# A change to a kernel

A Trainium2 kernel in Tile. Each change is traced through the code before it is run; then its result is given, and at the end why.

## The inputs

From the reference program:

~~~python
D_MODEL = 1024
BATCH = 1
SEQ = 512
DEPTH = 1
PLE_DIM = 256
ROPE_THETA = 10000.0
RMS_EPS = 1e-6
BLOCK = 128
SWA_WINDOW = 128
A_HEADS = 8
A_KV_HEADS = 2
A_HEAD_DIM = 64
A_WIDTH = A_HEADS * A_HEAD_DIM
B_HEADS = 8
Q_LORA = 256
KV_LORA = 128
NOPE_DIM = 64
ROPE_DIM = 32
V_DIM = 64
B_WIDTH = B_HEADS * V_DIM
SPLIT_SIZES = (A_HEADS * A_HEAD_DIM,
               A_KV_HEADS * A_HEAD_DIM,
               A_KV_HEADS * A_HEAD_DIM,
               Q_LORA,
               KV_LORA,
               ROPE_DIM,
               2 * D_MODEL)
IN_COLS = 768 + 416 + 2 * D_MODEL
D_FF = 2816
CONV_W = 3
kernel_name = "hybrid_swa_mla_gated_block"
_drawn_inputs = setup_inputs
def setup_inputs(seed: int = 0) -> dict:
    key = jax.random.key(seed)
    ks = jax.random.split(key, 24)
    f32 = jnp.float32
    def w(k, shape, fan_in):
        return jax.random.normal(k, shape, f32) * (fan_in ** -0.5)
    def gain(k, dim):
        return 1.0 + 0.02 * jax.random.normal(k, (DEPTH, dim), f32)
    x = jax.random.normal(ks[0], (BATCH, SEQ, D_MODEL), f32)
    p = jax.random.normal(ks[1], (DEPTH, BATCH, SEQ, PLE_DIM), f32)
    start = jax.random.randint(ks[2], (BATCH, 1), 0, 1024, dtype=jnp.int32)
    positions = (start + jnp.arange(SEQ, dtype=jnp.int32)[None, :]).astype(jnp.int32)
    return {
        "x": x,
        "p": p,
        "positions": positions,
        "attn_pre_norm": gain(ks[3], D_MODEL),
        "attn_post_norm": gain(ks[4], D_MODEL),
        "w_in": w(ks[5], (DEPTH, D_MODEL, IN_COLS), D_MODEL),
        "b_gate": 0.01 * jax.random.normal(ks[6], (DEPTH, 2 * D_MODEL), f32),
        "sinks": 0.5 * jax.random.normal(ks[7], (DEPTH, A_HEADS), f32),
        "q_a_norm": gain(ks[8], Q_LORA),
        "w_uq": w(ks[9], (DEPTH, Q_LORA, B_HEADS * (NOPE_DIM + ROPE_DIM)), Q_LORA),
        "kv_a_norm": gain(ks[10], KV_LORA),
        "w_ukv": w(ks[11], (DEPTH, KV_LORA, B_HEADS * (NOPE_DIM + V_DIM)), KV_LORA),
        "w_branch_a": w(ks[12], (DEPTH, A_WIDTH, D_MODEL), A_WIDTH),
        "w_branch_b": w(ks[13], (DEPTH, B_WIDTH, D_MODEL), B_WIDTH),
        "w_out": w(ks[14], (DEPTH, D_MODEL, D_MODEL), D_MODEL),
        "mlp_pre_norm": gain(ks[15], D_MODEL),
        "mlp_post_norm": gain(ks[16], D_MODEL),
        "w_up": w(ks[17], (DEPTH, D_MODEL, 2 * D_FF), D_MODEL),
        "conv_w": w(ks[18], (DEPTH, CONV_W, 2 * D_FF), CONV_W),
        "conv_b": 0.01 * jax.random.normal(ks[19], (DEPTH, 2 * D_FF), f32),
        "w_down": w(ks[20], (DEPTH, D_FF, D_MODEL), D_FF),
        "ple_norm": gain(ks[21], D_MODEL),
        "w_ple_gate": w(ks[22], (DEPTH, D_MODEL, D_MODEL), D_MODEL),
        "w_ple": w(ks[23], (DEPTH, PLE_DIM, D_MODEL), PLE_DIM),
    }
def setup_inputs(seed=0):
    import zlib
    import numpy as np
    out = dict(_drawn_inputs(seed))
    spreads = {}
    factors = {'attn_post_norm': 3.654,
     'b_gate': 8.0,
     'sinks': 38.096,
     'q_a_norm': 5.739,
     'kv_a_norm': 3.113,
     'mlp_pre_norm': 3.58,
     'mlp_post_norm': 18.268,
     'conv_b': 7.261,
     'ple_norm': 64.0}
    for name, (base, spread) in spreads.items():
        noise = np.random.default_rng([zlib.crc32(name.encode()), seed]).standard_normal(out[name].shape)
        drawn = base * np.exp(spread * noise) if base else spread * noise
        out[name] = __import__('jax').numpy.asarray(drawn.astype(out[name].dtype))
    for name, factor in factors.items():
        out[name] = (out[name] * factor).astype(out[name].dtype)
    return out
~~~

## The kernel

This version passes the check below. Parts that the changes do not touch are left out, as marked.

~~~python
from contextlib import ExitStack
import numpy as np
import concourse.bass as bass
import concourse.tile as tile
from concourse import mybir
F32 = mybir.dt.float32
F32R = mybir.dt.float32r
I32 = mybir.dt.int32
AF = mybir.ActivationFunctionType
ALU = mybir.AluOpType
PSUM = bass.MemoryType.PSUM
P = 128
S = 512
NB = 4
D = 1024
DFF = 2816
NPAIR = DFF // P
EPS = 1e-6
NEG = -1e30
TWO_PI = 2.0 * np.pi
C1 = float(np.float32(6.28125))
C2 = float(np.float32(TWO_PI - 6.28125))
C3 = float(np.float32(TWO_PI - 6.28125 - float(np.float32(TWO_PI - 6.28125))))
MAGIC = 12582912.0
PP_ATT, PP_QA, PP_KVA, PP_BG, PP_W0, PP_W1, PP_W2, PP_CB = 0, 8, 10, 11, 27, 71, 115, 159
# ... lines 26 to 28 left out
def hybrid_kernel(ctx, tc, T):
    nc = tc.nc
    act, dve, pool = nc.scalar, nc.vector, nc.gpsimd
    order = mybir.DependencyInfo(mybir.DependencyClass.NoSync, mybir.DependencyReason.DATA)
    class pe:
        last = {}
        @staticmethod
        def chain(out, ins):
            key = out.tensor.name
            if key in pe.last:
                tc.add_manual_dep(ins.ins, pe.last[key], order, reason="psum order")
            pe.last[key] = ins.ins.name
# ... lines 41 to 44 left out
        def transpose(out, *a):
            pe.chain(out, nc.tensor.transpose(out, *a))
    def opened(**kw):
        cm = tc.tile_pool(reuse_waits="tile", **kw)
        p = cm.__enter__()
        return p, lambda: cm.__exit__(None, None, None)
    def f32(ap):
        return ap.bitcast(F32)
    def split(hi, lo, src):
        act.activation(hi, src, AF.Copy)
        dve.tensor_tensor(lo, src, f32(hi), ALU.subtract)
    def mm3(out, lh, ll, rh, rl, start, stop):
# ... lines 57 to 62 stand in the diff
    mhalf = cpool.tile([P, 8], F32, name="mhalf")
    sm = cpool
    def small(name, w=4, bufs=4):
# ... lines 66 to 71 stand in the diff
        pool.tensor_tensor(out, v[:, :w], mhalf[:, :w], ALU.pow)
    xp, close_xp = opened(name="xp", bufs=1, side="right")
    cqp, close_cqp = opened(name="cqp", bufs=1, side="right")
    yp, close_yp = opened(name="yp", bufs=1, side="right")
    kvp, close_kvp = opened(name="kvp", bufs=1, side="right")
    sp, close_sp = opened(name="sp", bufs=1, side="right")
    qkp, close_qkp = opened(name="qkp", bufs=1, side="left")
    ca, close_ca = opened(name="ca", bufs=1, side="left")
# ... lines 80 to 92 stand in the diff
            for i in range(parts):
                u = slice(i * w, (i + 1) * w)
                dve.tensor_copy(hi[:, u], raw[:, u])
# ... lines 96 to 102 stand in the diff
    xnat = kvp.tile([P, NB, D], F32, name="xnat", tag="ga")
    cst = ca.tile([P, CS_N - CS_ONE], F32, name="cst")
    co = lambda a, b: cst[:, a - CS_ONE:b - CS_ONE]
    ones = co(CS_ONE, CS_SWA)
    mswa = co(CS_SWA, CS_CAU)
    mcau = co(CS_CAU, CS_INV)
# ... lines 109 to 118 stand in the diff
            b = slice(n * P, (n + 1) * P)
            mm3(ps[n][:, :width], xh[:, k, b], xl[:, k, b], hi[:, w], lo[:, w], k == 0, k == 7)
    for k in range(8):
        nc.sync.dma_start(xraw[:, k, :], T["xT"][k])
        g = pp[:, PP_ATT + k:PP_ATT + k + 1]
        act.activation(xh[:, k, :], xraw[:, k, :], AF.Copy, scale=g)
        dve.scalar_tensor_tensor(xl[:, k, :], xraw[:, k, :], g, f32(xh[:, k, :]), ALU.mult, ALU.subtract)
        if k % 2 == 0:
            hi, lo = chunk(T["wC"][k // 2], 768, 2 if k == 0 else 1)
        proj(psC, hi, lo, k, k % 2, 384)
    nc.sync.dma_start(posi, T["pos"])
    nc.sync.dma_start(cst, T["cst"][:, P:])
    nc.sync.dma_start(ident, T["cst"][:, :P])
    for n in range(NB):
        nc.sync.dma_start(xnat[:, n, :], T["x"][n * P:(n + 1) * P, :])
    nc.sync.dma_start(sink, T["sinks"].partition_broadcast(P))
    ssx = cpool.tile([P, NB], F32, name="ssx")
    rstd = cpool.tile([P, NB], F32, name="rstd")
    for n in range(NB):
        act.activation(xnat[:, n, :], xnat[:, n, :], AF.Square, accum_out=ssx[:, n:n + 1])
    rsqrt(rstd, ssx, 1.0 / D, NB)
    posf = cpool.tile([P, NB], F32, name="posf")
    dve.tensor_copy(posf, posi)
    c1t = ca.tile([P, NB, 32], F32, name="c1t")
    s2t = ca.tile([P, NB, 2, 32], F32, name="s2t")
    c1r = ca.tile([P, NB, 32], F32, name="c1r")
    s2r = ca.tile([P, NB, 2, 32], F32, name="s2r")
    ang = c1t
    tmp = c1r
    for n in range(NB):
        dve.tensor_scalar(ang[:, n, :], inv, posf[:, n:n + 1], None, ALU.mult)
    dve.tensor_scalar(tmp, ang, float(1.0 / TWO_PI), MAGIC, ALU.mult, ALU.add)
    dve.tensor_scalar(tmp, tmp, -MAGIC, None, ALU.add)
    for c in (C1, C2, C3):
        dve.scalar_tensor_tensor(ang, tmp, -c, ang, ALU.mult, ALU.add)
    dve.tensor_scalar(ang, ang, float(np.float32(np.pi)), float(-np.float32(np.pi)), ALU.min, ALU.max)
    act.activation(s2t[:, :, 1, :], ang, AF.Sin)
    act.activation(tmp, ang, AF.Abs)
    dve.tensor_scalar(tmp, tmp, -1.0, float(np.pi / 2), ALU.mult, ALU.add)
    act.activation(c1t, tmp, AF.Sin)
    dve.tensor_scalar(s2t[:, :, 0, :], s2t[:, :, 1, :], -1.0, None, ALU.mult)
    act.activation(small("warm", 1), mhalf[:, :1], AF.Exp)
    rb = rstd.unsqueeze(2)
    dve.tensor_tensor(c1r, c1t, rb.to_broadcast([P, NB, 32]), ALU.mult)
    for hf in range(2):
        dve.tensor_tensor(s2r[:, :, hf, :], s2t[:, :, hf, :], rb.to_broadcast([P, NB, 32]), ALU.mult)
    def rope(src, h, w, c, s2, a, b):
        dve.tensor_tensor(a, src, c.unsqueeze(1).unsqueeze(1).to_broadcast([P, h, 2, w]), ALU.mult)
# ... lines 167 to 176 stand in the diff
        qn, b = stage[:, n, :], work("qb")
        v4 = lambda t: t[:, :512].rearrange("p (h s w) -> p h s w", h=8, s=2)
        rope(v4(psA[n]), 8, 32, c1r[:, n, :], s2r[:, n, :, :], v4(qn), v4(b))
        pool.tensor_tensor(qn, qn, b[:, :512], ALU.add)
        return qn
    def q_tr(n, qn, ptile):
        pt = ptile("qt")
        for i in range(4):
            pe.transpose(pt[:, i * P:(i + 1) * P], qn[:, i * P:(i + 1) * P], ident)
        pv = pt.rearrange("p (i t) -> p i t", i=4)
        b = slice(n * P, (n + 1) * P)
        act.activation(St[0:64, 0:4, b], pv[0:64], AF.Copy)
        act.activation(St[64:128, 4:8, b], pv[64:128], AF.Copy)
        dve.tensor_tensor(St[64:128, 0:4, b], pv[0:64], f32(St[0:64, 0:4, b]), ALU.subtract)
        dve.tensor_tensor(St[0:64, 4:8, b], pv[64:128], f32(St[64:128, 4:8, b]), ALU.subtract)
    khl = kvp.tile([P, 2, 2, S], F32R, name="khl", tag="kva")
    vhl = kvp.tile([P, 2, NB, P], F32R, name="vhl", tag="kvb")
    kh, kl = khl[:, 0], khl[:, 1]
    vh, vl = vhl[:, 0], vhl[:, 1]
    stage = kvp.tile([P, 8, S], F32, name="stage", tag="ga")
    kpn = ca.tile([P, NB, 32], F32, name="kpn")
    def kv_rope(n):
        a, b = work("ka"), work("kb")
        va = lambda t, o: t[:, o:o + 128].rearrange("p (h s w) -> p h s w", h=2, s=2)
        rope(va(psB[n], 0), 2, 32, c1r[:, n, :], s2r[:, n, :, :], va(a, 0), va(b, 0))
        vb = lambda t, o: t[:, o:o + 32].rearrange("p (h s w) -> p h s w", h=1, s=2)
        rope(vb(psB[n], 256), 1, 16, c1r[:, n, 0:32:2], s2r[:, n, :, 0:32:2], vb(a, 128), vb(b, 128))
# ... lines 204 to 210 stand in the diff
                              b[:, :128].rearrange("p (g w) -> p g w", g=2), ALU.add)
        dve.tensor_tensor(kpn[:, n, :], a[:, 128:160], b[:, 128:160], ALU.add)
        return kn
    def k_tr(n, kn, ptile):
        pt = ptile("kt")
        for g in range(2):
            pe.transpose(pt[:, g * P:(g + 1) * P], kn[:, g * P:(g + 1) * P], ident)
        b = slice(n * P, (n + 1) * P)
# ... lines 219 to 224 stand in the diff
        r = rstd[:, n:n + 1]
        j = work("junk")
        act.activation(j[:, :256], psC[n][:, :256], AF.Square, scale=r, accum_out=ssc[:, 0, n:n + 1])
        act.activation(j[:, 256:384], psC[n][:, 256:384], AF.Square, scale=r, accum_out=ssc[:, 1, n:n + 1])
    vv = small("rsv", 8)
    for t, w in ((0, 256), (1, 128)):
        dve.tensor_scalar(vv[:, 4 * t:4 * t + 4], ssc[:, t, :], 1.0 / w, EPS, ALU.mult, ALU.add)
    rf = rsc.rearrange("p a b -> p (a b)")
    pool.tensor_tensor(rf, vv, mhalf, ALU.pow)
    dve.tensor_tensor(rsc, rsc, rstd.unsqueeze(1).to_broadcast([P, 2, NB]), ALU.mult)
    cqT = [cqp.tile([P, 3, S], F32R, name=f"cqT{i}", tag=f"cq{i}") for i in range(2)]
    cns = []
    for n in range(NB):
        cn = stage[:, 4 + n, :]
# ... lines 239 to 285 stand in the diff
        return ga[:, m, :] if m < 8 else gx[(m - 8) // 3][:, (m - 8) % 3, :]
    def gates(ms):
        for m in ms:
            if m == 8:
                gx.extend(cqp.tile([P, 3, S], F32, name=f"gx{i}", tag=f"cq{i}") for i in range(2))
            hi, lo = chunk(T["wg"][m])
            ps = accT("psg")
            for k in range(8):
# ... lines 294 to 350 stand in the diff
        return h, l
    def swa_scores(n, g):
        K = 256 if n else 128
        ks = slice(max(0, n - 1) * P, (n + 1) * P)
        mk = mswa if n else mswa[:, P:]
        b = slice(n * P, (n + 1) * P)
        s = work("sw")
        m, nm, sums, es = small("m"), small("nm"), small("sums"), small("es")
        for half in range(2):
            sc = scT("sc")
            for u in range(2):
                h = 4 * g + 2 * half + u
                o = sc[:, u * K:(u + 1) * K]
                pe.matmul(o, St[:, h, b], kh[:, g, ks], start=True, stop=False)
                pe.matmul(o, St[:, h, b], kl[:, g, ks], start=False, stop=True)
            for u in range(2):
                i = 2 * half + u
                h = 4 * g + i
                o = sc[:, u * K:(u + 1) * K]
                dve.tensor_tensor_reduce(
                    out=s[:, i * K:(i + 1) * K], in0=o, in1=mk, scale=0.125, scalar=sink[:, h:h + 1],
                    op0=ALU.add, op1=ALU.max, accum_out=m[:, i:i + 1])
        dve.tensor_scalar(nm, m, -1.0, None, ALU.mult)
        dve.tensor_tensor(es, sink[:, 4 * g:4 * g + 4], nm, ALU.add)
        for i in range(4):
            w = slice(i * K, (i + 1) * K)
            act.activation(s[:, w], s[:, w], AF.Exp, bias=nm[:, i:i + 1], accum_out=sums[:, i:i + 1])
        act.activation(es, es, AF.Exp)
        den = small("den")
        dve.tensor_tensor(den, sums, es, ALU.add)
        dve.reciprocal(den, den)
        sv = s[:, :4 * K].rearrange("p (i w) -> p i w", i=4)
        pool.tensor_tensor(sv, sv, den.unsqueeze(2).to_broadcast([P, 4, K]), ALU.mult)
        return s
    def swa_pt(n, g, s):
        K = 256 if n else 128
        out = []
        for t in range(K // P):
            pt = ptT("ptw")
            for i in range(4):
                pe.transpose(pt[:, i * P:(i + 1) * P], s[:, i * K + t * P:i * K + (t + 1) * P], ident)
            h, l = pt_pair("pw")
            split(h, l, pt)
            out.append((h, l))
        return out
    def swa_pv(n, g, pts):
        pv = pvT("pvw")
        for t, (h, l) in enumerate(pts):
            kb = n - len(pts) + 1 + t
            mm3(pv, vh[:, kb, :], vl[:, kb, :], h, l, t == 0, t == len(pts) - 1)
        r = slice(64 * g, 64 * g + 64)
        b = slice(n * P, (n + 1) * P)
        pvv = pv.rearrange("p (i t) -> p i t", i=4)
# ... lines 404 to 410 stand in the diff
        m, nm, sums = small("m"), small("nm"), small("sums")
        sc = {}
        sc[3] = scT("scm")
        sc[2] = scT("scm")
        z = scT("scm")
        sc[1], sc[0] = z[:, :256], z[:, 256:384]
        for n in (3, 2, 1, 0):
            K = (n + 1) * P
            pe.matmul(sc[n][:, :K], qT[:, h, n * P:(n + 1) * P], kT[:, h, :K], start=True, stop=True)
        for n in (3, 2, 1, 0):
            K = (n + 1) * P
            o = sc[n][:, :K]
            dve.tensor_tensor_reduce(
                out=s[:, OFF[n]:OFF[n] + K], in0=o, in1=mcau[:, S - K:], scale=B_SC, scalar=NEG,
                op0=ALU.add, op1=ALU.max, accum_out=m[:, n:n + 1])
# ... lines 426 to 432 stand in the diff
            w = slice(OFF[n], OFF[n] + (n + 1) * P)
            dve.tensor_scalar(s[:, w], s[:, w], den[:, n:n + 1], None, ALU.mult)
        return s
    def mla_pt(h, s):
        out = []
        for js in ((0,), (1,), (2, 3)):
            pt = ptT("ptm")
            o = 0
            for j in js:
                for n in range(j, NB):
                    pe.transpose(pt[:, o:o + P], s[:, OFF[n] + j * P:OFF[n] + (j + 1) * P], ident)
                    o += P
            hh, ll = pt_pair("pm")
            split(hh[:, :o], ll[:, :o], pt[:, :o])
            o = 0
            for j in js:
                w = (NB - j) * P
                out.append((hh[:, o:o + w], ll[:, o:o + w]))
                o += w
        return out
    def mla_pv(h, pts):
        pv = pvT("pvm")
        c = slice((h // 2) * P, (h // 2 + 1) * P)
        for j, (hh, ll) in enumerate(pts):
            mm3(pv[:, j * P:], vbh[:, j, c], vbl[:, j, c], hh, ll, j == 0, j == NB - 1)
        r = slice(64 * (h % 2), 64 * (h % 2) + 64)
        act.activation(ybT[0][r, h // 2, :], pv[r, :], AF.Copy)
# ... lines 460 to 468 stand in the diff
        pts = hot(swa_pt, *st, ss.pop(i))
        if i + 2 < len(steps):
# ... lines 471 to 478 stand in the diff
    ybT = [ybT_[:, 0], ybT_[:, 1]]
    ms = {0: hot(mla_scores, 0)}
    hi, lo = chunk(T["wukv"][:, 512:], 512)
    for n in range(NB):
        ps = accT("psv")
        b = slice(n * P, (n + 1) * P)
        mm3(ps, cqT[0][:, 2, b], cqT[1][:, 2, b], hi[:, :512], lo[:, :512], True, True)
        split(vbh[:, n, :], vbl[:, n, :], ps)
    ms[1] = hot(mla_scores, 1)
    for h in range(8):
        pts = hot(mla_pt, h, ms.pop(h))
# ... lines 490 to 502 stand in the diff
    W.update(pool=wb, raw=3, hi=4, lo=4)
    mxp, close_mxp = opened(name="mxp", bufs=1, side="left")
# ... lines 505 to 543 stand in the diff
    xnp, close_xnp = opened(name="xnp", bufs=1, side="right")
    xn = xnp.tile([P, NB, D], F32, name="xn")
# ... lines 546 to 554 stand in the diff
    hT = [hp.tile([P, 8, S], F32R, name=f"hT{i}", tag=f"hT{i}") for i in range(2)]
    ck, close_ck = opened(name="ck", bufs=1, side="right")
    def half_pass(ps, half, blocks, chunks, lh, ll):
        nk = 2 * len(chunks)
        for c, (hi, lo) in enumerate(chunks):
            for kk in range(2):
                k = 2 * c + kk
                w = slice(kk * S, (kk + 1) * S)
                for n in blocks:
                    b = slice(n * P, (n + 1) * P)
                    mm3(ps[n][half], lh[:, k, b], ll[:, k, b], hi[:, w], lo[:, w], k == 0, k == nk - 1)
    def post_norm(n, ps, gp, gn):
        t = ck.tile([P, D], F32, name="t", tag="t", bufs=3)
        s1, s2, r1, r2, v = (small(f"q{i}", 2 if i == 0 else 1) for i in range(5))
        for h in range(2):
            act.activation(t[:, h * S:(h + 1) * S], ps[h], AF.Square, accum_out=s1[:, h:h + 1])
        dve.tensor_scalar(v, s1[:, 0:1], 1.0 / D, EPS, ALU.mult, ALU.add)
        dve.scalar_tensor_tensor(v, s1[:, 1:2], 1.0 / D, v, ALU.mult, ALU.add)
        pool.tensor_tensor(r1, v, mhalf[:, :1], ALU.pow)
        for h in range(2):
            w = slice(h * S, (h + 1) * S)
            dve.scalar_tensor_tensor(t[:, w], ps[h], r1, gp[:, w], ALU.mult, ALU.mult)
        dve.tensor_tensor(xn[:, n, :], t, xn[:, n, :], ALU.add)
        act.activation(t, xn[:, n, :], AF.Square, accum_out=s2)
        rsqrt(r2, s2, 1.0 / D, 1)
        dve.scalar_tensor_tensor(t, xn[:, n, :], r2, gn, ALU.mult, ALU.mult)
        return t
    def to_hT(n, t):
        with tc.high_priority(HOT):
            b = slice(n * P, (n + 1) * P)
            for h in range(2):
                pt = bank(n, "ptr")
                for k in range(4):
                    pe.transpose(pt[:, k * P:(k + 1) * P], t[:, (4 * h + k) * P:(4 * h + k + 1) * P], ident)
                v = pt.rearrange("p (k t) -> p k t", k=4)
                ks = slice(4 * h, 4 * h + 4)
                act.activation(hT[0][:, ks, b], v, AF.Copy)
# ... lines 592 to 595 left out
    W.update(pool=wx)
    ch = [chunk(T["wo"][4 + c]) for c in range(4)]
    W.update(pool=wb)
# ... lines 599 to 610 left out
    def up_mms(ps, chs, cols, pcols):
        for gv in range(2):
            hi, lo = chs[gv]
# ... lines 614 to 632 left out
    def up_half(j, cols):
        ps = banks(j + (2 if cols.start else 0), "puh")
# ... lines 635 to 641 left out
    ps = up_half(1, h0)
    to_hT(2, ts[2])
    us.append(ck.tile([P, 2, S], F32, name="us1", tag="t", bufs=3))
# ... lines 645 to 650 left out
    for j in range(2, NPAIR):
        cj = [chunk(T["wup"][2 * j + gv]) for gv in range(2)]
        ps = banks(j + 2, "pu")
# ... lines 654 to 657 left out
    def down_pass(half, blocks):
        for c in range(NPAIR // 2):
            hi, lo = chunk(T["wd"][half * (NPAIR // 2) + c])
# ... lines 661 to 678 left out
    lp, close_lp = opened(name="lp", bufs=1, side="left")
    W.update(pool=lp, raw=2)
# ... lines 681 to 686 left out
    def gate_mms(pg, blocks, halves):
        for k in range(8):
            hi, lo = cg[k]
            for n in blocks:
                b = slice(n * P, (n + 1) * P)
                for half in halves:
                    w = slice(half * S, (half + 1) * S)
                    mm3(pg[n, half], hT[0][:, k, b], hT[1][:, k, b], hi[:, w], lo[:, w], k == 0, k == 7)
    def finish(n, half, pg, parts=1):
        o = lp.tile([P, S], F32, name="o", tag="o", bufs=4)
        q = S // parts
        for i in range(parts):
            u = slice(i * q, (i + 1) * q)
            w = slice(half * S + i * q, half * S + (i + 1) * q)
            act.activation(o[:, u], pg[:, u], AF.Sigmoid)
            dve.tensor_tensor(o[:, u], o[:, u], e[:, n, w], ALU.mult)
            dve.tensor_tensor(o[:, u], o[:, u], xn[:, n, w], ALU.add)
            nc.sync.dma_start(T["out"][n * P:(n + 1) * P, w], o[:, u])
    pg = {(n, half): bank(n, "pg") for n in (0, 1) for half in range(2)}
    gate_mms(pg, (0, 1), (0, 1))
    raw = lp.tile([P, 1024], F32, name="wraw", tag="wraw", bufs=2)
    nc.sync.dma_start(raw, T["pT"].rearrange("p a b -> p (a b)"))
    split(ph.rearrange("p a b -> p (a b)"), pl.rearrange("p a b -> p (a b)"), raw)
    for k in range(2):
        raw = lp.tile([P, 1024], F32, name="wraw", tag="wraw", bufs=2)
        nc.sync.dma_start(raw, T["wp"][k])
        split(wph[:, k, :], wpl[:, k, :], raw)
    for n in range(NB):
        b = slice(n * P, (n + 1) * P)
        for half in range(2):
            ps = bank(2 + n % 2, "pe")
            w = slice(half * S, (half + 1) * S)
            for k in range(2):
                mm3(ps, ph[:, k, b], pl[:, k, b], wph[:, k, w], wpl[:, k, w], k == 0, k == 1)
            act.activation(e[:, n, w], ps, AF.Copy)
    for n, half in pg:
        finish(n, half, pg[n, half])
    for n in (2, 3):
        for half in range(2):
# ... lines 726 to 732 stand in the diff
    x = np.asarray(i["x"])[0]
    W = np.asarray(i["w_in"])[0]
    xT = x.T.reshape(8, P, S)
    wq = W[:, :512].reshape(D, 2, 4, 64).transpose(0, 2, 1, 3).reshape(D, 512)
    wB = np.concatenate([W[:, 512:768], W[:, 1152:1184]], 1)
    wC = W[:, 768:1152]
    two = lambda w: w.reshape(4, 2, P, -1).transpose(0, 2, 1, 3).reshape(4, P, -1)
    uq = np.asarray(i["w_uq"])[0].reshape(2, P, 8, 96)
# ... lines 741 to 747 stand in the diff
    col = lambda v: np.asarray(v).reshape(-1, P).T
    cw = np.asarray(i["conv_w"])[0].reshape(3, 2, NPAIR, P).transpose(0, 3, 2, 1).reshape(3, P, 2 * NPAIR)
    cb = np.asarray(i["conv_b"])[0].reshape(2, NPAIR, P).transpose(2, 1, 0).reshape(P, 2 * NPAIR)
    pp = np.concatenate([col(i["attn_pre_norm"][0]), col(i["q_a_norm"][0]), col(i["kv_a_norm"][0]),
                         col(i["b_gate"][0]), cw[0], cw[1], cw[2], cb], 1)
    q, k = np.arange(P)[:, None], np.arange(P)[None, :]
    tri = np.where(k <= q, 0.0, NEG)
    inv = np.float32(10000.0) ** (-(np.arange(0, 64, 2, dtype=np.float32) / np.float32(64)))
    cst = np.concatenate([np.eye(P), np.ones((P, P)), np.where(k > q, 0.0, NEG), tri,
                          np.zeros((P, 384)), tri, np.broadcast_to(inv, (P, 32))], 1).astype(np.float32)
    return {
        "x": f(x),
        "xT": f(xT),
        "wA": f(two(wq)),
        "wB": f(two(wB)),
        "wC": f(two(wC)),
        "wg": f(W[:, 1184:].reshape(8, P, 16, P).transpose(2, 1, 0, 3).reshape(16, P, 1024)),
# ... lines 765 to 771 stand in the diff
        "wpg": f(np.asarray(i["w_ple_gate"])[0].reshape(8, P, D)),
        "wp": f(np.asarray(i["w_ple"])[0].reshape(2, P, D)),
        "pT": f(np.asarray(i["p"])[0, 0].T.reshape(2, P, S).transpose(1, 0, 2)),
        "pp": f(pp),
        "pos": f(np.asarray(i["positions"])[0].reshape(NB, P).T),
        "sinks": f(np.asarray(i["sinks"])[0]),
        "attn_post": f(np.asarray(i["attn_post_norm"])[0]),
        "mlp_pre": f(np.asarray(i["mlp_pre_norm"])[0]),
        "mlp_post": f(np.asarray(i["mlp_post_norm"])[0]),
        "ple_norm": f(np.asarray(i["ple_norm"])[0]),
# ... lines 782 to 789 stand in the diff
    nc = bacc.Bacc("TRN2", target_bir_lowering=False, num_devices=1)
    T = {}
    for name, a in arrays.items():
        T[name] = nc.dram_tensor(f"in_{name}", a.shape, mybir.dt.from_np(a.dtype), kind="ExternalInput").ap()
    T["out"] = nc.dram_tensor("out_0", (S, D), F32, kind="ExternalOutput").ap()
    with tile.TileContext(nc, **TCKW) as tc:
        with ExitStack() as ctx:
            hybrid_kernel(ctx, tc, T)
    return nc
def kernel(**inputs):
    from concourse.bass_utils import run_bass_kernel_spmd as run
# ... lines 801 to 803 left out
    return r.results[0]["out_0"].reshape(1, S, D)
~~~

## The check

Each version is built for the chip and then run in the instruction-level simulator with its race detector on. The run must end, and the outputs must be finite and agree with the reference within bounds. A version can fail by a data race, a semaphore race, a deadlock, NaN or inf, wrong values, a read of memory that it has not written, or a refusal by the build. The simulator fills memory that was never written with NaN and refuses most reads of bytes that still belong to an earlier tile. Tile gives a tile its slot at its first write; tiles of one tag take their slots in the order in which the code first writes them, while other ready work may be reordered; a deadlock over slots is found when the kernel is built.

## Change 1, to the kernel above

~~~diff
--- before.py
+++ after.py
@@ -57,6 +57,9 @@
         pe.matmul(out, lh, rh, start=start, stop=False)
         pe.matmul(out, lh, rl, start=False, stop=False)
         pe.matmul(out, ll, rh, start=False, stop=stop)
+    def hot(f, *args):
+        with tc.high_priority(HOT):
+            return f(*args)
     cpool, close_cpool = opened(name="cpool", bufs=1, side="left")
     ident = cpool.tile([P, P], F32, name="ident")
     pp = cpool.tile([P, PP_N], F32, name="pp")
@@ -66,6 +69,8 @@
         return sm.tile([P, w], F32, name=name, tag=f"s_{name}", bufs=bufs)
     nc.sync.dma_start(pp, T["pp"])
     dve.memset(mhalf, -0.5)
+    hb = cpool.tile([P, 16], F32, name="hb")
+    dve.tensor_scalar(hb, pp[:, PP_BG:PP_BG + 16], 0.5, None, ALU.mult)
     def rsqrt(out, ss, inv_n, w):
         v = small("rs", 8)
         dve.tensor_scalar(v[:, :w], ss, inv_n, EPS, ALU.mult, ALU.add)
@@ -80,13 +85,20 @@
     wa, close_wa = opened(name="wa", bufs=1, side="left")
     wk, close_wk = opened(name="wk", bufs=1, side="left")
     W = {"pool": wa, "raw": 2, "hi": 3, "lo": 2}
+    yt = yp.tile([P, 4, 1024], F32R, name="yt")
+    yaT = [yt[:, 2 * i:2 * i + 2, :].rearrange("p a (b t) -> p (a b) t", b=2) for i in range(2)]
+    W["slots"] = [yt[:, i, :] for i in range(4)]
     def chunk(src, n=1024, parts=1):
         raw = W["pool"].tile([P, 1024], F32, name="wraw", tag="wraw", bufs=W["raw"])
         w = n // parts
         for i in range(parts):
             nc.sync.dma_start(raw[:, i * w:(i + 1) * w], src[:, i * w:(i + 1) * w])
         hi = W["pool"].tile([P, 1024], F32R, name="whi", tag="whi", bufs=W["hi"])
-        lo = W["pool"].tile([P, 1024], F32R, name="wlo", tag="wlo", bufs=W["lo"])
+        if W["slots"]:
+            lo = W["slots"].pop(0)
+            W["slots"].append(lo)
+        else:
+            lo = W["pool"].tile([P, 1024], F32R, name="wlo", tag="wlo", bufs=W["lo"])
         if parts == 1:
             split(hi[:, :n], lo[:, :n], raw[:, :n])
         else:
@@ -96,7 +108,7 @@
                 dve.tensor_tensor(lo[:, u], raw[:, u], f32(hi[:, u]), ALU.subtract)
         return hi, lo
     def work(name="wkt"):
-        return wk.tile([P, 1280], F32, name=name, tag="wkt", bufs=2)
+        return wk.tile([P, 1280], F32, name=name, tag="wkt", bufs=3)
     xh = xp.tile([P, 8, S], F32R, name="xh")
     xl = xp.tile([P, 8, S], F32R, name="xl")
     xraw = sp.tile([P, 8, S], F32, name="xraw", tag="sp")
@@ -109,10 +121,12 @@
     inv = co(CS_INV, CS_N)
     posi = cpool.tile([P, NB], I32, name="posi")
     sink = cpool.tile([P, 8], F32, name="sink")
-    ps1, close_ps1 = opened(name="ps1", bufs=1, space=PSUM)
-    psB = [ps1.tile([P, S], F32, name=f"psB{n}", tag="b", bufs=4) for n in range(NB)]
-    psC = [ps1.tile([P, S], F32, name=f"psC{n}", tag="a", bufs=4) for n in range(NB)]
-    bt = lambda name: ps1.tile([P, S], F32, name=name, tag="b", bufs=4)
+    psp, close_psp = opened(name="psp", bufs=1, space=PSUM)
+    accT, ptT, scT, pvT = (
+        (lambda name, tag=tag, bufs=bufs: psp.tile([P, S], F32, name=name, tag=tag, bufs=bufs))
+        for tag, bufs in (("acc", 2), ("pt", 2), ("sc", 3), ("pv", 1)))
+    psC = [f("psC") for f in (accT, accT, ptT, ptT)]
+    psB = [f("psB") for f in (scT, scT, scT, pvT)]
     def proj(ps, hi, lo, k, kk, width):
         w = slice(kk * width, (kk + 1) * width)
         for n in range(NB):
@@ -167,10 +181,6 @@
         for hf in range(2):
             dve.tensor_tensor(b[:, :, hf, :], src[:, :, 1 - hf, :],
                               s2[:, hf:hf + 1, :].to_broadcast([P, h, w]), ALU.mult)
-    for c in range(4):
-        hi, lo = chunk(T["wB"][c], 576)
-        for kk in range(2):
-            proj(psB, hi, lo, 2 * c + kk, kk, 288)
     rbc = cpool.tile([P, S], F32, name="rbc")
     St = sp.tile([P, 8, S], F32R, name="St", tag="sp")
     def q_rope(n):
@@ -204,7 +214,7 @@
         r = rstd[:, n:n + 1]
         act.activation(vh[:, n, :], psB[n][:, 128:256], AF.Copy, scale=r)
         dve.scalar_tensor_tensor(vl[:, n, :], psB[n][:, 128:256], r, f32(vh[:, n, :]), ALU.mult, ALU.subtract)
-        kn = wk.tile([P, 256], F32, name="kn", tag="qn", bufs=5)
+        kn = stage[:, n, :]
         kd = kn[:, :256].rearrange("p (g u w) -> p g u w", g=2, u=2)
         for u in range(2):
             dve.tensor_tensor(kd[:, :, u, :], a[:, :128].rearrange("p (g w) -> p g w", g=2),
@@ -219,6 +229,10 @@
         pv = pt[:, :256].rearrange("p (g t) -> p g t", g=2)
         act.activation(kh[:, :, b], pv, AF.Copy)
         dve.tensor_tensor(kl[:, :, b], pv, f32(kh[:, :, b]), ALU.subtract)
+    def a_chunk(c):
+        hi, lo = chunk(T["wA"][c])
+        for kk in range(2):
+            proj(psA, hi, lo, 2 * c + kk, kk, 512)
     ssc = cpool.tile([P, 2, NB], F32, name="ssc")
     rsc = cpool.tile([P, 2, NB], F32, name="rsc")
     for n in range(NB):
@@ -239,47 +253,59 @@
         act.activation(cn[:, :256], psC[n][:, :256], AF.Copy, scale=rsc[:, 0, n:n + 1])
         dve.tensor_scalar(cn[:, 256:384], psC[n][:, 256:384], rsc[:, 1, n:n + 1], None, ALU.mult)
         cns.append(cn)
-    kT = qkp.tile([96, 8, S], F32, name="kT")
+    for c in range(4):
+        hi, lo = chunk(T["wB"][c], 576)
+        for kk in range(2):
+            proj(psB, hi, lo, 2 * c + kk, kk, 288)
+    psA = [f("psA") for f in (accT, accT, ptT, ptT)]
+    a_chunk(0)
+    for n in range(NB):
+        k_tr(n, kv_rope(n), scT)
     qT = qkp.tile([96, 8, S], F32, name="qT")
     for t in range(3):
-        pt = bt("pct")
+        pt = scT("pct")
         for n in range(NB):
             pe.transpose(pt[:, n * P:(n + 1) * P], cns[n][:, t * P:(t + 1) * P], ident)
         g = pp[:, PP_QA + t:PP_QA + t + 1]
         act.activation(cqT[0][:, t, :], pt, AF.Copy, scale=g)
         dve.scalar_tensor_tensor(cqT[1][:, t, :], pt, g, f32(cqT[0][:, t, :]), ALU.mult, ALU.subtract)
-    for n in range(NB):
-        k_tr(n, kv_rope(n), bt)
+    hi, lo = chunk(T["wuqp"], 512)
+    qps = []
+    for n in range(NB):
+        ps = scT("psqp")
+        b = slice(n * P, (n + 1) * P)
+        for k in range(2):
+            w = slice(k * 256, (k + 1) * 256)
+            mm3(ps[:, :256], cqT[0][:, k, b], cqT[1][:, k, b], hi[:, w], lo[:, w], k == 0, k == 1)
+        qp, bb = stage[:, 4 + n, :256], stage[:, 4 + n, 256:]
+        v4 = lambda t: t[:, :256].rearrange("p (h s w) -> p h s w", h=8, s=2)
+        rope(v4(ps), 8, 16, c1t[:, n, 0:32:2], s2t[:, n, :, 0:32:2], v4(qp), v4(bb))
+        pool.tensor_tensor(qp, qp, bb, ALU.add)
+        qps.append(qp)
+    a_chunk(1)
     dg = work("dg")
     for n in range(NB):
         dve.tensor_scalar(dg[:, n * P:(n + 1) * P], ident, rstd[:, n:n + 1], None, ALU.mult)
-    pr = bt("pr")
+    pr = scT("pr")
     pe.matmul(pr, ones, dg[:, :S], start=True, stop=True)
     act.activation(rbc, pr, AF.Copy)
-    pk = bt("pk")
-    for n in range(NB):
-        pe.transpose(pk[:32, n * P:(n + 1) * P], kpn[:, n, :], ident)
-    dve.tensor_copy(kT[64:96, 0, :], pk[:32, :])
-    for h in range(1, 8):
-        dve.tensor_copy(kT[64:96, h, :], kT[64:96, 0, :])
-    psA = [ps1.tile([P, S], F32, name=f"psA{n}", tag="a", bufs=4) for n in range(NB)]
-    for c in range(4):
-        hi, lo = chunk(T["wA"][c])
-        for kk in range(2):
-            proj(psA, hi, lo, 2 * c + kk, kk, 512)
-    close_ps1()
-    def bank_pool(tag, bufs):
-        p, close = opened(name="ps_" + tag, bufs=1, space=PSUM)
-        return (lambda name: p.tile([P, S], F32, name=name, tag=tag, bufs=bufs)), close
-    accT, close_acc = bank_pool("acc", 2)
-    ptT, close_pt = bank_pool("pt", 2)
-    scT, close_sc = bank_pool("sc", 3)
-    pvT, close_pv = bank_pool("pv", 1)
-    qn = q_rope(0)
-    for n in range(NB):
-        qnext = q_rope(n + 1) if n < 3 else None
-        q_tr(n, qn, ptT)
+    for g in range(2):
+        pt = scT("pqp")
+        for n in range(NB):
+            pe.transpose(pt[:, n * P:(n + 1) * P], qps[n][:, g * P:(g + 1) * P], ident)
+        for i in range(4):
+            if i % 2:
+                act.activation(qT[64:96, 4 * g + i, :], pt[32 * i:32 * i + 32, :], AF.Copy)
+            else:
+                dve.tensor_copy(qT[64:96, 4 * g + i, :], pt[32 * i:32 * i + 32, :])
+    a_chunk(2)
+    a_chunk(3)
+    qn = hot(q_rope, 0)
+    for n in range(NB):
+        qnext = hot(q_rope, n + 1) if n < 3 else None
+        hot(q_tr, n, qn, scT)
         qn = qnext
+    W["slots"] = None
     ga = kvp.tile([P, 8, S], F32, name="ga", tag="ga")
     gx = []
     def gate(m):
@@ -294,57 +320,52 @@
                 w = slice(k * P, (k + 1) * P)
                 mm3(ps, hi[:, w], lo[:, w], xh[:, k, :], xl[:, k, :], k == 0, k == 7)
                 yield 650
-            dve.tensor_tensor(gate(m), ps, rbc, ALU.mult)
-    def mla_prep():
-        hi, lo = chunk(T["wuqp"], 512)
-        qps = []
-        for n in range(NB):
-            ps = accT("psqp")
-            b = slice(n * P, (n + 1) * P)
-            for k in range(2):
-                w = slice(k * 256, (k + 1) * 256)
-                mm3(ps[:, :256], cqT[0][:, k, b], cqT[1][:, k, b], hi[:, w], lo[:, w], k == 0, k == 1)
-            qp, bb = (wk.tile([P, 256], F32, name=f"qp{i}", tag="qn", bufs=5) for i in range(2))
-            v4 = lambda t: t[:, :256].rearrange("p (h s w) -> p h s w", h=8, s=2)
-            rope(v4(ps), 8, 16, c1t[:, n, 0:32:2], s2t[:, n, :, 0:32:2], v4(qp), v4(bb))
-            pool.tensor_tensor(qp, qp, bb, ALU.add)
-            qps.append(qp)
-            yield 650
+            g = gate(m)
+            dve.tensor_tensor(g, ps, rbc, ALU.mult)
+            act.activation(g, g, AF.Tanh, scale=0.5, bias=hb[:, m:m + 1])
+    def branch_a():
+        for m in range(8):
+            if m % 2 == 0:
+                hi, lo = chunk(T["wba"][m // 2])
+            ps = accT("psba")
+            for k in range(4):
+                w = slice((m % 2) * S + k * P, (m % 2) * S + (k + 1) * P)
+                mm3(ps, hi[:, w], lo[:, w], yaT[0][:, k, :], yaT[1][:, k, :], k == 0, k == 3)
+                yield 650
+            g = gate(m)
+            dve.scalar_tensor_tensor(g, g, 1.0, ps, ALU.add, ALU.mult)
+    kT = qkp.tile([96, 8, S], F32, name="kT")
+    def latent_parts():
         hi, lo = chunk(T["wukv"])
         for j in range(4):
             w = slice(j * P, (j + 1) * P)
             ps = accT("pskn")
             mm3(ps, hi[:, w], lo[:, w], cqT[0][:, 2, :], cqT[1][:, 2, :], True, True)
+            yield 650
             act.activation(kT[0:64, 2 * j, :], ps[0:64, :], AF.Copy)
             dve.tensor_copy(kT[0:64, 2 * j + 1, :], ps[64:128, :])
-            yield 650
         hi, lo = chunk(T["wuqn"])
         for j in range(4):
             ps = accT("psqn")
             for k in range(2):
                 w = slice(k * 512 + j * P, k * 512 + (j + 1) * P)
                 mm3(ps, hi[:, w], lo[:, w], cqT[0][:, k, :], cqT[1][:, k, :], k == 0, k == 1)
+                yield 650
             act.activation(qT[0:64, 2 * j, :], ps[0:64, :], AF.Copy)
             dve.tensor_copy(qT[0:64, 2 * j + 1, :], ps[64:128, :])
-            yield 1300
-        for g in range(2):
-            pt = accT("pqp")
-            for n in range(NB):
-                pe.transpose(pt[:, n * P:(n + 1) * P], qps[n][:, g * P:(g + 1) * P], ident)
-            for i in range(4):
-                if i % 2:
-                    act.activation(qT[64:96, 4 * g + i, :], pt[32 * i:32 * i + 32, :], AF.Copy)
-                else:
-                    dve.tensor_copy(qT[64:96, 4 * g + i, :], pt[32 * i:32 * i + 32, :])
-            yield 430
-    fillers = [gates(range(EARLY)), mla_prep(), gates(range(EARLY, 14))]
+        pk = accT("pk")
+        for n in range(NB):
+            pe.transpose(pk[:32, n * P:(n + 1) * P], kpn[:, n, :], ident)
+        dve.tensor_copy(kT[64:96, 0, :], pk[:32, :])
+        for h in range(1, 8):
+            dve.tensor_copy(kT[64:96, h, :], kT[64:96, 0, :])
+    fillers = [gates(range(2)), latent_parts(), gates(range(2, 14))]
     def fill(ns):
         while ns > 0 and fillers:
             try:
                 ns -= next(fillers[0])
             except StopIteration:
                 fillers.pop(0)
-    yaT = [yp.tile([P, 4, S], F32R, name=f"yaT{i}") for i in range(2)]
     def pt_pair(name):
         h = wk.tile([P, S], F32R, name=name + "h", tag="pth", bufs=3)
         l = wk.tile([P, S], F32R, name=name + "l", tag="ptl", bufs=3)
@@ -404,7 +425,6 @@
         act.activation(yaT[0][r, :, b], pvv[r], AF.Copy)
         dve.tensor_tensor(yaT[1][r, :, b], pvv[r], f32(yaT[0][r, :, b]), ALU.subtract)
     OFF = (0, 128, 384, 768)
-    last_exp = [None]
     B_SC = float(96 ** -0.5)
     def mla_scores(h):
         s = work("sm")
@@ -426,7 +446,7 @@
         dve.tensor_scalar(nm, m, -1.0, None, ALU.mult)
         for n in (3, 2, 1, 0):
             w = slice(OFF[n], OFF[n] + (n + 1) * P)
-            last_exp[0] = act.activation(s[:, w], s[:, w], AF.Exp, bias=nm[:, n:n + 1], accum_out=sums[:, n:n + 1])
+            act.activation(s[:, w], s[:, w], AF.Exp, bias=nm[:, n:n + 1], accum_out=sums[:, n:n + 1])
         den = small("den")
         dve.reciprocal(den, sums)
         for n in (3, 2, 1, 0):
@@ -460,9 +480,7 @@
         dve.tensor_tensor(ybT[1][r, h // 2, :], pv[r, :], f32(ybT[0][r, h // 2, :]), ALU.subtract)
     steps = [(n, g) for n in range(NB) for g in range(2)]
     ss = {}
-    def hot(f, *args):
-        with tc.high_priority(HOT):
-            return f(*args)
+    fill(FILL0)
     for i in range(2):
         ss[i] = hot(swa_scores, *steps[i])
     for i, st in enumerate(steps):
@@ -471,8 +489,6 @@
             ss[i + 2] = hot(swa_scores, *steps[i + 2])
         fill(FILL)
         hot(swa_pv, *st, pts)
-    while len(fillers) > 1:
-        fill(100)
     vbh = kvp.tile([P, NB, S], F32R, name="vbh", tag="kva")
     vbl = kvp.tile([P, NB, S], F32R, name="vbl", tag="kvb")
     ybT_ = sp.tile([P, 2, 4, S], F32R, name="ybT", tag="sp")
@@ -490,13 +506,11 @@
         if h + 2 < 8:
             ms[h + 2] = hot(mla_scores, h + 2)
         hot(mla_pv, h, pts)
+    fillers.append(branch_a())
     fill(1e9)
-    for f in (close_pv, close_sc, close_pt, close_acc):
-        f()
     for f in (close_wk, close_wa):
         f()
     close_ca_later = close_ca
-    ps3, close_ps3 = opened(name="ps3", bufs=1, space=PSUM)
     close_ca_later()
     close_qkp()
     wb, close_wb = opened(name="wb", bufs=1, side="left")
@@ -505,39 +519,35 @@
     mxh = mxp.tile([P, 8, S], F32R, name="mxh")
     mxl = mxp.tile([P, 8, S], F32R, name="mxl")
     wk3, close_wk3 = opened(name="wk3", bufs=1, side="left")
-    p3 = lambda name: ps3.tile([P, S], F32, name=name, tag="p3", bufs=8)
+    p3 = [accT, accT, scT, scT, scT, ptT, ptT, pvT]
     def loadgain(src):
         t = bcp.tile([P, D], F32, name="gain", tag="gain", bufs=2)
-        nc.gpsimd.dma_start(t, src.partition_broadcast(P))
+        nc.sync.dma_start(t, src.partition_broadcast(P))
         return t
     for m in range(8):
         if m < 6:
             gb = gate(8 + m)
         else:
             hi, lo = chunk(T["wg"][8 + m])
-            pg = p3("pg")
+            pg = accT("pg")
             for k in range(8):
                 w = slice(k * P, (k + 1) * P)
                 mm3(pg, hi[:, w], lo[:, w], xh[:, k, :], xl[:, k, :], k == 0, k == 7)
             gb = wk3.tile([P, S], F32, name="gb", tag="gb", bufs=2)
             dve.tensor_tensor(gb, pg, rbc, ALU.mult)
-        for t, i in ((ga[:, m, :], m), (gb, 8 + m)):
-            sg = act.activation(t, t, AF.Sigmoid, bias=pp[:, PP_BG + i:PP_BG + i + 1])
-            tc.add_manual_dep(sg.ins, last_exp[0].ins.name, order, reason="table order")
-        hi, lo = chunk(T["wab"][m])
-        pa, pb = p3("pa"), p3("pb")
+            act.activation(gb, gb, AF.Tanh, scale=0.5, bias=hb[:, 8 + m:9 + m])
+        if m % 2 == 0:
+            ch_b = chunk(T["wbb"][m // 2])
+        hi, lo = ch_b
+        pb = p3[m]("pb")
         for k in range(4):
-            w = slice(k * P, (k + 1) * P)
-            mm3(pa, hi[:, w], lo[:, w], yaT[0][:, k, :], yaT[1][:, k, :], k == 0, k == 3)
-        for k in range(4):
-            w = slice((4 + k) * P, (5 + k) * P)
+            w = slice((m % 2) * S + k * P, (m % 2) * S + (k + 1) * P)
             mm3(pb, hi[:, w], lo[:, w], ybT[0][:, k, :], ybT[1][:, k, :], k == 0, k == 3)
         ta = wk3.tile([P, S], F32, name="ta", tag="ta", bufs=2)
-        dve.tensor_tensor(ta, pa, ga[:, m, :], ALU.mult)
-        dve.tensor_tensor(gb, pb, gb, ALU.mult)
-        dve.tensor_tensor(ta, ta, gb, ALU.add)
-        split(mxh[:, m, :], mxl[:, m, :], ta)
-    close_ps3()
+        dve.scalar_tensor_tensor(ta, gb, 1.0, pb, ALU.add, ALU.mult)
+        dve.tensor_tensor(ta, ta, ga[:, m, :], ALU.add)
+        act.activation(mxh[:, m, :], ta, AF.Copy, scale=0.5)
+        dve.scalar_tensor_tensor(mxl[:, m, :], ta, 0.5, f32(mxh[:, m, :]), ALU.mult, ALU.subtract)
     for f in (close_sp, close_kvp, close_yp, close_cqp, close_xp):
         f()
     bcp, close_bcp = opened(name="bcp", bufs=1, side="right")
@@ -546,9 +556,10 @@
     for n in range(NB):
         nc.scalar.dma_start(xn[:, n, :], T["x"][n * P:(n + 1) * P, :])
     g_post, g_next = loadgain(T["attn_post"]), loadgain(T["mlp_pre"])
-    ps4, close_ps4 = opened(name="ps4", bufs=1, space=PSUM)
+    pairs = [[accT, accT], [ptT, ptT], [scT, scT], [scT, pvT]]
     def bank(n, name):
-        return ps4.tile([P, S], F32, name=name, tag=f"y{n % 4}", bufs=2)
+        pairs[n % 4].append(pairs[n % 4].pop(0))
+        return pairs[n % 4][1](name)
     def banks(n, name):
         return [bank(n, name) for _ in range(2)]
     hp, close_hp = opened(name="hp", bufs=1, side="right")
@@ -726,7 +737,7 @@
             g = {(n, half): bank(n, "pg")}
             gate_mms(g, (n,), (half,))
             finish(n, half, g[n, half], 2 if n == 3 else 1)
-    for f in (close_lp, close_ck, close_hp, close_xnp, close_bcp, close_ps4, close_wb, close_cpool):
+    for f in (close_lp, close_ck, close_hp, close_xnp, close_bcp, close_psp, close_wb, close_cpool):
         f()
 def layouts(i):
     f = lambda a: np.ascontiguousarray(a)
@@ -741,7 +752,7 @@
     ukv = np.asarray(i["w_ukv"])[0].reshape(P, 8, 128)
     wa = np.asarray(i["w_branch_a"])[0].reshape(2, 4, 64, D).transpose(1, 0, 2, 3).reshape(4, P, D)
     wb = np.asarray(i["w_branch_b"])[0].reshape(4, P, D)
-    wab = np.concatenate([wa, wb], 0).reshape(8, P, 8, P).transpose(2, 1, 0, 3)
+    mt = lambda w: w.reshape(4, P, 4, 2, P).transpose(2, 1, 3, 0, 4).reshape(4, P, 1024)
     wo = np.asarray(i["w_out"])[0].reshape(4, 2, P, 2, 512).transpose(3, 0, 2, 1, 4)
     up = np.asarray(i["w_up"])[0].reshape(8, P, 2, NPAIR, P).transpose(3, 2, 1, 0, 4)
     wd = np.asarray(i["w_down"])[0].reshape(NPAIR // 2, 2, P, 2, 512).transpose(3, 0, 2, 1, 4)
@@ -765,7 +776,8 @@
         "wuqn": f(uq[..., :64].transpose(1, 0, 2, 3).reshape(P, 1024)),
         "wuqp": f(uq[..., 64:].transpose(1, 0, 2, 3).reshape(P, 512)),
         "wukv": f(np.concatenate([ukv[..., :64].reshape(P, 512), ukv[..., 64:].reshape(P, 512)], 1)),
-        "wab": f(wab.reshape(8, P, 1024)),
+        "wba": f(mt(wa)),
+        "wbb": f(mt(wb)),
         "wo": f(wo.reshape(8, P, 1024)),
         "wup": f(up.reshape(2 * NPAIR, P, 1024)),
         "wd": f(wd.reshape(NPAIR, P, 1024)),
@@ -782,8 +794,8 @@
         "cst": f(cst),
     }
 HOT = 20000
-EARLY = 3
-FILL = 4500
+FILL = 5000
+FILL0 = 15000
 TCKW = dict(schedule_with_timeline_sim=True)
 def build(arrays):
     import concourse.bacc as bacc
~~~

### Trace

1. Hunks in order.
- `hot` moves up.
- `hb` [P,16] is added in `cpool`, filled from `pp`.
- `yt` [P,4,1024] replaces the two `yaT` tiles. `W["slots"]` lends its four rows as `lo`.
- `wkt` goes from 2 to 3 buffers.
- One PSUM pool `psp` has tags acc 2, pt 2, sc 3, pv 1. `psC`, `psB` and `psA` use them.
- The wB projections move below the `cn` code, and `kn` moves into `stage`.
- wA is split into `a_chunk`. The rope part of the q latent moves up, with `qp` and `bb` in `stage[:, 4+n]`.
- `q_tr` uses sc.
- Gates become Tanh, `branch_a` is a generator, and `mla_prep` becomes `latent_parts`. The list is `fillers = [gates(range(2)), latent_parts(), gates(range(2, 14))]`.
- `fill(FILL0)` is added. `while len(fillers) > 1: fill(100)` is removed. `branch_a` is appended after MLA.
- The mixing phase uses `psp` tags and `wbb`, and `bank` rotates over `pairs`.
- Layouts `wba` and `wbb` are new. FILL becomes 5000 and FILL0 is 15000.

2. Banks. 2+2+3+1 = 8 tiles of [P,512] fp32, each 2 KiB, so every bank is used and none is over-committed. `psC` takes acc, acc, pt, pt, and `psB` takes sc, sc, sc, pv. `psA` again asks for acc, acc, pt, pt. Its first writes wait for the `cn` copies that read `psC`, which depend on nothing in `psA`. `kt` for n=0 needs an sc slot; `kv_rope(0)` is the last reader of `psB[0]` and frees it. That start-up sequence closes.

3. Does a borrowed `lo` row collide with `yaT`? `W["slots"]` is set to None after the last `q_tr`, and `if W["slots"]:` then falls through to a pool tile. `yaT` is first written in `swa_pv`, later in the code, on the same tile `yt`, so tile access history orders it after the projections. The view `"p a (b t) -> p (a b) t"` with b=2 gives [P,4,512], the shape that the readers index.

4. Gate algebra. sigmoid(z) = 0.5(1+tanh(z/2)). `scale=0.5, bias=hb` gives tanh(z/2), with `hb` half of `b_gate`. `branch_a` forms (g+1)·ps, the mixing code forms (gb+1)·pb, and the closing factor 0.5 is applied once to `mxh` and once inside `mxl`. `hb` is written from `pp` after its DMA. Values agree.

5. `mt`: a [512,1024] weight is reshaped to (k, p, m/2, m%2, c), transposed to (m/2, p, m%2, k, c) and reshaped to (4, P, 1024). The reader uses column `(m % 2) * S + k * P`. It matches.

6. SBUF. `wkt` gains 5120 bytes per partition, and the removed `qn` tag (5 × 1 KiB) gives back 5120. `hb` is the only other small addition, so space is not the concern.

7. With the `while len(fillers) > 1` loop removed, does `latent_parts` finish before `mla_scores(0)` reads `qT` and `kT`? Every yield costs 650. `fill(15000)` runs until ns is not positive: 23 yields use 14950, so 24 yields run. `fill(5000)` takes 8 yields (7 use 4550). `gates(range(2))` takes 16 yields and `latent_parts` takes 4 + 4·2 = 12. After FILL0, 8 of the 12 are done. The first `fill(FILL)` takes the other 4, then resumes into the `pk` code and StopIteration. The producers are emitted before the consumers.

8. The same count shows how far the third generator goes before MLA. The steps loop runs `fill(FILL)` 8 times, so yields total 24 + 64 = 88. Subtracting 16 + 12 leaves 60 for `gates(range(2, 14))`. Each gate has 8 yields, so m=2..8 take 56, and 4 remain. The 57th resume first emits the evacuation of m=8, then `chunk(T["wg"][9])`, `accT("psg")` and its k=0 matmuls. Suspension comes after k=3 of m=9.

9. What does the evacuation of m=8 need? At m==8, `gx.extend(cqp.tile(... tag=f"cq{i}") ...)`. `gate(8)` is `gx[0][:, 0, :]`, and `dve.tensor_tensor(g, ps, rbc, ALU.mult)` is the first write of `gx[0]`. Tag cq0 in `cqp` (bufs=1) has one slot, held by `cqT[0]`. That slot frees only after all accessors of `cqT[0]`. Among them is `mm3(ps, cqT[0][:, 2, b], cqT[1][:, 2, b], ...)` in the `psv` loop, which stands after the whole steps loop.

10. What do the `psv` matmuls need? `ps = accT("psv")` takes a slot of acc, which has two. Tiles of one tag are first written in code order, so the `psg` of m=8 and the `psg` of m=9 are both first written before `psv` of n=0. Can either be freed?
- `psg` of m=8 is read by the multiply into `gx[0]`, which waits for the cq0 slot.
- `psg` of m=9 is completed by its k=4..7 matmuls, which are free to run early even though they are emitted at `fill(1e9)`. Its reader writes `gx[0][:, 1, :]`, again the tile without a slot.

So both acc slots wait for cq0, cq0 waits for the `psv` matmuls, and `psv` waits for acc. `high_priority` does not help, because no ready instruction breaks the loop.

11. Could a different unfolding escape? Only if `psv` n=0 were first written before `psg` of m=9, which the tag order forbids. Other acc users, `pskn`, `psqn`, `pk` and gates 2..7, come earlier and drain into `kT`, `qT` and `ga`. The margin is small but definite: m=9's first matmul is yield 85 of 88.

12. Does the previous budget reach the same place? It had 8 fills of 4500, about 7 yields each, behind three gates and `mla_prep`. It stopped well below m=8, so no gate needing `gx` preceded `psv`. The new FILL0, the larger FILL and the shorter second generator create the crossing.

13. Remaining places, briefly. `pairs` holds three sc entries over two lists, and acc, pt and pv totals match their buffers. `p3` has eight entries for m=0..7. `branch_a` runs only in `fill(1e9)`, after all filler gates. Nothing there comes earlier than the loop in step 10.

14. Forecast: a cycle over slots among acc, cq0 and the `psv` matmuls, present on every schedule and met when the kernel is built. No numerical fault was found ahead of it. The expected first failure is a deadlock.

Verdict before the run: it deadlocks (chance of passing: 5 in 100).

### Result

The version deadlocked.

~~~text
DeadlockException: Deadlock detected!
Tile sm_1872 (needed by I-1883, InstCustomDveAnt from kernel.py::443) is waiting for a slot of tag 'wkt' of pool 'wk' (bufs=3); all of that tag's slots are held by sm_1689, sm_1740, sm_1806.
Tile scm_1942 (needed by I-1945, InstMatmult from kernel.py::43) is waiting for a slot of tag 'sc' of pool 'psp' (bufs=3); all of that tag's slots are held by scm_1876, scm_1877, scm_1878.
Tile pmh_1786 (needed by I-1788, InstActivation from kernel.py::54) is waiting for a slot of tag 'pth' of pool 'wk' (bufs=3); all of that tag's slots are held by pmh_1720, pmh_1728, pmh_1736.
Tile ptm_1798 (needed by I-1799, InstMatmult from kernel.py::46) is waiting for a slot of tag 'pt' of pool 'psp' (bufs=2); all of that tag's slots are held by ptm_1781, ptm_1790.
Tile gx0_1540 (needed by I-1600, InstTensorTensor from kernel.py::324) is waiting for a slot of tag 'cq0' of pool 'cqp' (bufs=1); all of that tag's slots are held by cqT0_322.
Tile psv_1665 (needed by I-1666, InstMatmult from kernel.py::43) is waiting for a slot of tag 'acc' of pool 'psp' (bufs=2); all of that tag's slots are held by psg_1548, psg_1608.
Tile wlo_2241 (needed by I-2243, InstTensorTensor from kernel.py::55) is waiting for a slot of tag 'wlo' (without tag= or offset=, a tile's tag is its name) of pool 'wa' (bufs=2); all of that tag's slots are held by wlo_1662, wlo_2208.
Tile wraw_2304 (needed by I-2305, InstDMACopy from kernel.py::95) is waiting for a slot of tag 'wraw' (without tag= or offset=, a tile's tag is its name) of pool 'wa' (bufs=2); all of that tag's slots are held by wraw_2238, wraw_2271.
Tile whi_2273 (needed by I-2275, InstActivation from kernel.py::54) is waiting for a slot of tag 'whi' (without tag= or offset=, a tile's tag is its name) of pool 'wa' (bufs=3); all of that tag's slots are held by whi_1661, whi_2207, whi_2240.
If the tiles on a line above must be live at the same time, raise bufs= for their tag or give some of them another tag.
[cut]
~~~

## Trying a fix

Steps 9 and 10 found this fault. `psv_1665` waits for `acc`, held by `psg_1548` and `psg_1608`, the sums of gates 8 and 9; `gx0_1540` waits for `cq0`, held by `cqT0_322`, which `psv` must still read. Gates 8 to 13 must follow the `psv` loop.

~~~diff
--- before.py
+++ after.py
@@ -360,5 +360,5 @@
         for h in range(1, 8):
             dve.tensor_copy(kT[64:96, h, :], kT[64:96, 0, :])
-    fillers = [gates(range(2)), latent_parts(), gates(range(2, 14))]
+    fillers = [gates(range(2)), latent_parts(), gates(range(2, 8))]
     def fill(ns):
         while ns > 0 and fillers:
@@ -507,5 +507,5 @@
             ms[h + 2] = hot(mla_scores, h + 2)
         hot(mla_pv, h, pts)
-    fillers.append(branch_a())
+    fillers.extend([gates(range(8, 14)), branch_a()])
     fill(1e9)
     for f in (close_wk, close_wa):
~~~

Gates 2 to 7 take 48 of the 60 remaining yields, so they end before the `psv` loop and drain into `ga`. The `gx` tiles now come after the last `cqT` reads, and `branch_a` still follows every filler gate. No storage is added and both budgets stay. The cut message may hide another cycle, for instance in the mixing phase or in the shared `sc` slots of `pairs`, but the printed waits all can hang from this one. Chance of passing: 85 in 100.

The patched version passed the check.

The run confirms that the ring is gone, and the check found no second fault behind it; the patched version was not run on a chip. The patch cures the fault and gives up emitting gate 8 and half of gate 9 among the window steps, so 12 yields of the fills go unused. "Gates 8 to 13 must follow" is too strong: with two `acc` slots, gate 8 alone could precede `psv`. Neither hunk was tested alone.

## Why change 1 failed

The rule that decides is stated with the check: a tile gets its slot at its first write, and tiles of one tag are first written in code order. So a later tile of the tag cannot overtake earlier ones, even when what those wait for cannot be released before the instructions that write it have run: here the `psv` matmuls write `psv` and are the last to read `cqT[0]`. Before the change the smaller fills stopped near m=4, short of the first gate that needs `gx`; only that budget protected these lines.

On a chip. The build stops while the instructions are being ordered, so no program exists and nothing reaches a chip.

The trace in hindsight. The trace reached the real cause. Steps 8 to 10 decided it, and they hold; the message lists the same holders. The deadlock agrees with step 11; that no other ordering escapes rests on the slot rule, not on this one build. The failing build tested no values of steps 3 to 5, since it stopped before any run. The patched version, which leaves their lines alone, ran and gave values within bounds. No second fault showed. Step 12's comparison with the earlier kernel holds: its fills end near m=4.

To carry over. When a change alters the budget or order of interleaved generators, count the yields up to the next fixed user of the shared tag, and check whether the tiles already first written there can fill every slot while they wait on a slot that only that later user can release.
